# Retuned phase schedule around routing, top-k and the first expert weights, with some work moved between engines and the expert-phase PSUM pools reordered

A Trainium2 kernel in Tile, reviewed for correctness before it was run.

## The reference

~~~python
import jax, jax.numpy as jnp
from jax import lax
import numpy as np
D_MODEL = 1024
BATCH = 1
SEQ = 512
DEPTH = 1
DEC_BATCH = 1
DEC_SEQ = 1024
PAST_LEN = 128
CONV_W = D_MODEL // 2
POOL_W = D_MODEL // 2
N_POOL_GROUPS = 4
POOL_GC = POOL_W // N_POOL_GROUPS
POOL_WINDOWS = (2, 4, 8, 16)
KERNEL_SIZE = 31
IN_COLS = 2 * CONV_W + POOL_W
N_EXPERTS = 16
CAPACITY_FACTOR = 2
D_EXPERT = 2 * D_MODEL
PLE_DIM = 256
EPS = 1e-6
kernel_name = "hybrid_conv_pool_ec_encoder"
def rmsnorm(x, g):
    xf = x.astype(jnp.float32)
    y = xf * lax.rsqrt(jnp.mean(xf * xf, axis=-1, keepdims=True) + EPS)
    return (y * g.astype(jnp.float32)).astype(x.dtype)
def layernorm(x, g, b):
    xf = x.astype(jnp.float32)
    mu = jnp.mean(xf, axis=-1, keepdims=True)
    var = jnp.mean(jnp.square(xf - mu), axis=-1, keepdims=True)
    y = (xf - mu) * lax.rsqrt(var + EPS)
    return (y * g.astype(jnp.float32) + b.astype(jnp.float32)).astype(x.dtype)
def conv_module(za, zg, conv_k, conv_b, ln_g, ln_b):
    u = za * jax.nn.sigmoid(zg)
    pad = KERNEL_SIZE // 2
    u = lax.conv_general_dilated(u, conv_k.astype(u.dtype), window_strides=(1,),
                                 padding=[(pad, pad)],
                                 dimension_numbers=("NWC", "WIO", "NWC"),
                                 feature_group_count=CONV_W)
    u = u + conv_b
    u = layernorm(u, ln_g, ln_b)
    return jax.nn.silu(u)
def centred_mean_minus_self(u, w):
    L = u.shape[1]
    uf = u.astype(jnp.float32)
    c = jnp.cumsum(uf, axis=1)
    c = jnp.concatenate([jnp.zeros_like(c[:, :1]), c], axis=1)
    t = jnp.arange(L)
    lo = jnp.maximum(t - w // 2, 0)
    hi = jnp.minimum(t + w // 2 - 1, L - 1)
    s = jnp.take(c, hi + 1, axis=1) - jnp.take(c, lo, axis=1)
    cnt = (hi - lo + 1).astype(jnp.float32)[None, :, None]
    return (s / cnt - uf).astype(u.dtype)
def pool_module(zp, pool_w, pool_scale):
    B, L, _ = zp.shape
    zg = zp.reshape(B, L, N_POOL_GROUPS, POOL_GC)
    pooled = jnp.stack([centred_mean_minus_self(zg[:, :, g], POOL_WINDOWS[g])
                        for g in range(N_POOL_GROUPS)], axis=2)
    y = jnp.einsum("blgc,gcd->blgd", pooled, pool_w) * pool_scale
    return y.reshape(B, L, POOL_W)
def expert_choice_moe(h, w_router, w_gate, w_up, w_down):
    B, L, D = h.shape
    n_tok = B * L
    t = h.reshape(n_tok, D)
    probs = jax.nn.softmax((t @ w_router).astype(jnp.float32), axis=-1)
    cap = CAPACITY_FACTOR * n_tok // N_EXPERTS
    gates, idx = lax.top_k(probs.T, cap)
    xe = jnp.take(t, idx, axis=0)
    a = jnp.einsum("ecd,edf->ecf", xe, w_gate)
    b = jnp.einsum("ecd,edf->ecf", xe, w_up)
    ye = jnp.einsum("ecf,efd->ecd", jax.nn.silu(a) * b, w_down)
    ye = ye * gates[..., None].astype(ye.dtype)
    out = jnp.zeros_like(t).at[idx.reshape(-1)].add(ye.reshape(-1, D))
    return out.reshape(B, L, D)
def run_trunk(x, p, norm1_g, w_in, conv_k, conv_b, conv_ln_g, conv_ln_b, pool_w, pool_scale,
              w_out, norm2_g, w_router, w_gate, w_up, w_down, w_ple, w_pg, b_pg, final_g):
    for i in range(DEPTH):
        h = rmsnorm(x, norm1_g[i])
        z = h @ w_in[i]
        za = z[..., :CONV_W]
        zg = z[..., CONV_W:2 * CONV_W]
        zp = z[..., 2 * CONV_W:]
        yc = conv_module(za, zg, conv_k[i], conv_b[i], conv_ln_g[i], conv_ln_b[i])
        yp = pool_module(zp, pool_w[i], pool_scale[i])
        x = x + jnp.concatenate([yc, yp], axis=-1) @ w_out[i]
        x = x + expert_choice_moe(rmsnorm(x, norm2_g[i]), w_router[i], w_gate[i], w_up[i], w_down[i])
        gate = jax.nn.sigmoid(x @ w_pg[i] + b_pg[i])
        x = x + gate * (p[i] @ w_ple[i])
    return rmsnorm(x, final_g)
def setup_inputs(seed: int = 0) -> dict:
    key = jax.random.key(seed)
    ks = jax.random.split(key, 24)
    f = jnp.float32
    nrm = lambda k, shape, scale: jax.random.normal(k, shape, f) * scale
    return {
        "x_prompt": nrm(ks[0], (BATCH, SEQ, D_MODEL), 1.0),
        "x_sample": nrm(ks[1], (DEC_BATCH, DEC_SEQ, D_MODEL), 1.0),
        "p_prompt": nrm(ks[2], (DEPTH, BATCH, SEQ, PLE_DIM), 1.0),
        "p_sample": nrm(ks[3], (DEPTH, DEC_BATCH, DEC_SEQ, PLE_DIM), 1.0),
        "norm1_g": 1.0 + nrm(ks[4], (DEPTH, D_MODEL), 0.02),
        "w_in": nrm(ks[5], (DEPTH, D_MODEL, IN_COLS), D_MODEL ** -0.5),
        "conv_k": nrm(ks[6], (DEPTH, KERNEL_SIZE, 1, CONV_W), KERNEL_SIZE ** -0.5),
        "conv_b": nrm(ks[7], (DEPTH, CONV_W), 0.02),
        "conv_ln_g": 1.0 + nrm(ks[8], (DEPTH, CONV_W), 0.02),
        "conv_ln_b": nrm(ks[9], (DEPTH, CONV_W), 0.02),
        "pool_w": nrm(ks[10], (DEPTH, N_POOL_GROUPS, POOL_GC, POOL_GC), POOL_GC ** -0.5),
        "pool_scale": 1.0 + nrm(ks[11], (DEPTH, N_POOL_GROUPS, POOL_GC), 0.1),
        "w_out": nrm(ks[12], (DEPTH, D_MODEL, D_MODEL), D_MODEL ** -0.5),
        "norm2_g": 1.0 + nrm(ks[13], (DEPTH, D_MODEL), 0.02),
        "w_router": nrm(ks[14], (DEPTH, D_MODEL, N_EXPERTS), D_MODEL ** -0.5),
        "w_gate": nrm(ks[15], (DEPTH, N_EXPERTS, D_MODEL, D_EXPERT), D_MODEL ** -0.5),
        "w_up": nrm(ks[16], (DEPTH, N_EXPERTS, D_MODEL, D_EXPERT), D_MODEL ** -0.5),
        "w_down": nrm(ks[17], (DEPTH, N_EXPERTS, D_EXPERT, D_MODEL), D_EXPERT ** -0.5),
        "w_ple": nrm(ks[18], (DEPTH, PLE_DIM, D_MODEL), PLE_DIM ** -0.5),
        "w_pg": nrm(ks[19], (DEPTH, D_MODEL, D_MODEL), D_MODEL ** -0.5),
        "b_pg": nrm(ks[20], (DEPTH, D_MODEL), 0.02),
        "final_g": 1.0 + nrm(ks[21], (D_MODEL,), 0.02),
    }
def reference(x_prompt, x_sample, p_prompt, p_sample, norm1_g, w_in, conv_k, conv_b, conv_ln_g,
              conv_ln_b, pool_w, pool_scale, w_out, norm2_g, w_router, w_gate, w_up, w_down,
              w_ple, w_pg, b_pg, final_g):
    y_prompt = run_trunk(x_prompt, p_prompt, norm1_g, w_in, conv_k, conv_b, conv_ln_g, conv_ln_b,
                         pool_w, pool_scale, w_out, norm2_g, w_router, w_gate, w_up, w_down,
                         w_ple, w_pg, b_pg, final_g)
    y_sample = run_trunk(x_sample, p_sample, norm1_g, w_in, conv_k, conv_b, conv_ln_g, conv_ln_b,
                         pool_w, pool_scale, w_out, norm2_g, w_router, w_gate, w_up, w_down,
                         w_ple, w_pg, b_pg, final_g)
    return (y_prompt, y_sample)
_drawn_inputs = setup_inputs
def setup_inputs(seed=0):
    import zlib
    import numpy as np
    out = dict(_drawn_inputs(seed))
    spreads = {}
    factors = {'norm1_g': 3.583,
     'conv_b': 3.83,
     'conv_ln_g': 5.438,
     'conv_ln_b': 6.709,
     'norm2_g': 4.704,
     'b_pg': 200.0,
     'final_g': 20.769}
    for name, (base, spread) in spreads.items():
        noise = np.random.default_rng([zlib.crc32(name.encode()), seed]).standard_normal(out[name].shape)
        drawn = base * np.exp(spread * noise) if base else spread * noise
        out[name] = __import__('jax').numpy.asarray(drawn.astype(out[name].dtype))
    for name, factor in factors.items():
        out[name] = (out[name] * factor).astype(out[name].dtype)
    return out
~~~

## The kernel before

This version passed the check below.

Parts that the change does not touch are left out, as marked.

~~~python
from contextlib import ExitStack
import concourse.bass as bass
from concourse import mybir
from concourse._compat import with_exitstack
F32 = mybir.dt.float32
F32R = mybir.dt.float32r
BF16 = mybir.dt.bfloat16
I32 = mybir.dt.int32
U32 = mybir.dt.uint32
AF = mybir.ActivationFunctionType
OP = mybir.AluOpType
AX = mybir.AxisListType
PSUM = bass.MemoryType.PSUM
SBUF = bass.MemoryType.SB
P = 128
D = 1024
KD = D // P
LP, LS = 512, 1024
T = LP + LS
CW = 512
KS = 31
NE = 16
FE = 2048
KF = FE // P
CP, CS = 64, 128
PLE = 256
EPS = 1e-6
NQ4 = 4
KP = 4 * NQ4
@with_exitstack
def encoder(ctx: ExitStack, tc, xp, xs_, pp, ps_, norm1_g, w_in, conv_k, conv_b, ln_g, ln_b, pool_w,
            pool_scale, w_out, norm2_g, w_router, w_gate, w_up, w_down, w_ple, w_pg, b_pg, final_g,
            yp, ys):
    nc = tc.nc
    ctx.enter_context(tc.manual_schedule())
    yT_d = tc.dram_tile([KD, P, T], F32, name="yT_d")
    acc_d = {"s": tc.dram_tile([LS, D], F32, name="acc_s"), "p": tc.dram_tile([LP, D], F32, name="acc_p")}
# ... lines 38 to 48 left out
    lft, rgt = ExitStack(), ExitStack()
    ctx.enter_context(lft)
    ctx.enter_context(rgt)
    def lpool(name, bufs, st=None):
        return (st or lft).enter_context(tc.tile_pool(name=name, bufs=bufs, side="left"))
    def rpool(name, bufs, st=None):
        return (st or rgt).enter_context(tc.tile_pool(name=name, bufs=bufs, side="right"))
    const = rpool("const", 1)
    small = rpool("small", 4)
    ident = const.tile([P, P], F32, name="ident")
    anti_s = const.tile([P, P], F32, name="anti_s")
    anti_p = const.tile([P, P], F32, name="anti_p")
    icnt = const.tile([P, 2, 4, 8], F32, name="icnt")
    nc.gpsimd.memset(icnt, 1.0)
    for g in range(4):
        h = 1 << g
        for i in range(h):
            nc.gpsimd.memset(icnt[:, 0, g, i:i + 1], 1.0 / (i + h))
        for i in range(h - 1):
            nc.gpsimd.memset(icnt[:, 1, g, i:i + 1], 1.0 / (2 * h - 1 - i))
    vT = const.tile([P, 32], F32, name="vT")
    kT = const.tile([P, 4, 32], F32, name="kT")
    g1T, g2T, cbT = vT[:, 0:8], vT[:, 8:16], vT[:, 16:20]
    lgT, lbT, psT = vT[:, 20:24], vT[:, 24:28], vT[:, 28:32]
    wr = const.tile([P, KD, NE], F32, name="wr")
    sel = const.tile([P, NE], F32, name="sel")
    idx_s = const.tile([P, NE], I32, name="idx_s")
    idx_p = const.tile([P, NE], I32, name="idx_p")
    idx_pp = const.tile([P, NE // 2], I32, name="idx_pp")
    gt_s = const.tile([P, NE], F32, name="gt_s")
    gt_p = const.tile([P, NE], F32, name="gt_p")
# ... lines 80 to 83 left out
    BLK = [LP, LP + 512, 0]
    OUT0 = [LP, LP + 496, 0]
    OUTN = [496, 528, 512]
    ROW = [LP + i * P for i in range(8)] + [i * P for i in range(4)]
    LN = [(0, 2), (2, 1), (3, 2), (5, 2), (7, 1), (8, 2), (10, 2)]
    ps_stack = ExitStack()
    ctx.enter_context(ps_stack)
    ps_z = ps_stack.enter_context(tc.tile_pool(name="psZ", bufs=5, space=PSUM))
    ps_ab = ExitStack()
    ctx.enter_context(ps_ab)
    ps_a = ps_ab.enter_context(tc.tile_pool(name="psA", bufs=1, space=PSUM))
    ps_m = ps_ab.enter_context(tc.tile_pool(name="psM", bufs=1, space=PSUM))
    wbig = lpool("wbig", 8)
    xTp = lpool("xT", 2)
    lf2 = ExitStack()
    ctx.enter_context(lf2)
    stg = lpool("stg", 4, lf2)
    lnp = lpool("ln", 1, lf2)
    ra = ExitStack()
    ctx.enter_context(ra)
    up = rpool("u", 2, ra)
    gp = rpool("gp", 2, ra)
# ... lines 106 to 108 left out
    jp = a1.tile([P, P], I32, name="jp")
    nc.gpsimd.iota(jp, pattern=[[1, P]], base=0, channel_multiplier=-1)
    nc.vector.tensor_scalar(ident, jp, 0.0, None, op0=OP.is_equal)
    def newton(v, y, n, eng):
        t = small.tile([P, 4], F32, name="nw_t")[:, :n]
        for _ in range(3):
            if n == 1 and eng is nc.vector:
                eng.scalar_tensor_tensor(t, y, v, y, op0=OP.mult, op1=OP.mult)
            else:
                eng.tensor_mul(t, y, y)
                eng.tensor_mul(t, t, v)
            eng.tensor_scalar(t, t, -0.5, 1.5, op0=OP.mult, op1=OP.add)
            eng.tensor_mul(y, y, t)
    def seed(v, n):
        si = small.tile([P, 4], F32, name="nw_i")[:, :n]
        y = small.tile([P, 4], F32, name="nw_y")[:, :n]
        nc.vector.tensor_scalar(si.bitcast(I32), v.bitcast(I32), 1, None, op0=OP.logical_shift_right)
        nc.vector.tensor_scalar(y.bitcast(I32), si.bitcast(I32), -1.0, float(0x5F3759DF), op0=OP.mult, op1=OP.add)
        return y
    XR, SSQ, RS = {}, {}, {}
    def x_load(t):
        if t in (2, 3):
            if t == 2:
                XR["23"] = gp.tile([P, 2, D], F32, name="u4", bufs=1)
            XR[t] = XR["23"][:, t - 2, :]
        else:
            XR[t] = stg.tile([P, D], F32, name="st")
        nc.sync.dma_start(XR[t], xrow(ROW[t], P))
    def x_sq(t, w):
        if t % w == 0:
            SSQ["x"] = small.tile([P, 4], F32, name="xsq")
        junk = a1.tile([P, D], BF16, name="junk")
        nc.scalar.activation(junk, XR[t], AF.Square, accum_out=SSQ["x"][:, t % w:t % w + 1])
    def x_rs(t, w, eng=nc.vector):
        v = SSQ.pop("x")[:, :w]
        nc.vector.tensor_scalar(v, v, 1.0 / D, EPS, op0=OP.mult, op1=OP.add)
        y = seed(v, w)
        newton(v, y, w, eng)
        for i in range(w):
            RS[t + i] = y[:, i:i + 1]
    def x_scale(t):
        if t < 4:
            nc.vector.tensor_scalar(XR[t], XR[t], RS.pop(t), None, op0=OP.mult)
        else:
            nc.scalar.activation(XR[t], XR[t], AF.Copy, scale=RS.pop(t))
    xTh, xTl = {}, {}
    def x_T(t, between=None):
        x = XR.pop(t)
        h, i = divmod(t, 2)
        if i == 0:
            xTh[h] = xTp.tile([P, KD, 256], F32R, name="xTh")
            xTl[h] = xTp.tile([P, KD, 256], F32R, name="xTl")
        for q in range(2):
            pt = ps_z.tile([P, 4, P], F32, name="pz")
# ... lines 163 to 170 left out
    WI, WRAW = {}, {}
    def wi_load(n):
        c, j = divmod(n, 3)
        if n % 4 < 2:
            WRAW[n] = lnp.tile([P, KD, P], F32, name=("lb", "sq")[n % 4])
        else:
            WRAW[n] = stg.tile([P, KD, P], F32, name="st")
        f = (4 + c, c, 8 + c)[j]
        nc.sync.dma_start(WRAW[n], w_in[0, :, f * P:(f + 1) * P].rearrange("(k p) n -> p k n", p=P))
    def wi_mul(n):
        nc.vector.tensor_mul(WRAW[n], WRAW[n], g1T[:, :, None].to_broadcast([P, KD, P]))
    def wi_hi(n):
        c, j = divmod(n, 3)
        if c not in WI:
            WI[c] = (wbig.tile([P, KD, 3 * P], F32R, name="wb"), wbig.tile([P, KD, 3 * P], F32R, name="wb"))
# ... lines 186 to 191 left out
    vraw = a1.tile([32, P], F32, name="vraw")
# ... lines 193 to 200 left out
    vraw2 = a1.tile([24, P], F32, name="vraw2")
    kraw = a1.tile([KS, CW], F32, name="pl")
# ... lines 203 to 206 left out
    pw = gp.tile([P, 544], F32, name="ws")[:, :512].rearrange("p (g d) -> p g d", g=4)
    nc.sync.dma_start(pw, pool_w[0].rearrange("g c d -> c g d"))
    nc.sync.dma_start(wr, w_router[0].rearrange("(k p) e -> p k e", p=P))
    pv = ps_m.tile([P, 512], F32, name="pm")
    nc.tensor.transpose(pv[:, 0:8], vraw[:8, :], ident[:8, :8])
    nc.vector.tensor_copy(g1T, pv[:, 0:8])
    def params():
        pv = ps_m.tile([P, 512], F32, name="pm")
# ... lines 215 to 242 left out
    diag = a1.tile([P, 4, 4, NQ4, 32], F32, name="diag")
    pwh = a1.tile([P, 4, P], F32R, name="pwh")
    pwl = a1.tile([P, 4, P], F32R, name="pwl")
    KS4 = {}
    def kshift():
        pk = ps_m.tile([P, 512], F32, name="pm")
# ... lines 249 to 253 left out
        t = KS4["t"] = yo.tile([P, 528], F32, name="yc")
# ... lines 255 to 263 left out
    def consts3():
        jq = a1.tile([P, P], I32, name="jp")
        nc.gpsimd.iota(jq, pattern=[[1, P]], base=0, channel_multiplier=1)
        jr = a1.tile([P, P], F32, name="vraw")
        nc.vector.tensor_scalar(anti_s, jq, 127.0, None, op0=OP.is_equal)
# ... lines 269 to 272 left out
        for k in range(KD):
            nc.vector.tensor_scalar(wr[:, k, :], wr[:, k, :], g2T[:, k:k + 1], None, op0=OP.mult)
    uhalo = a1.tile([P, 4, 31], F32, name="uhalo")
    zhalo = a1.tile([P, 4, 24], F32, name="zhalo")
    UOFF = [15, 31, 15]
    ZOFF = [8, 24, 8]
    U, Z, PZ = {}, {}, {}
    def z_mm(b, c, h, mid, job, it):
        hh = 2 * b + h
        pz = ps_z.tile([P, 2, 256], F32, name="pz")
        wh, wl = WI[c]
        for j in (0, 1, 2):
# ... lines 285 to 288 left out
            if j == 2:
                pq = ps_z.tile([P, 2, 256], F32, name="pz")
# ... lines 291 to 299 left out
    def z_out(b, c, h):
        if h == 0:
            U[b, c] = up.tile([P, 560], F32, name="u")
            Z[b, c] = zpp.tile([P, 544], F32, name="z")
# ... lines 304 to 313 left out
        sg = gp.tile([P, 256], F32, name="sg")
        nc.scalar.activation(sg, pz[:, 0, :], AF.Sigmoid)
        nc.vector.tensor_mul(U[b, c][:, UOFF[b] + h * 256:UOFF[b] + (h + 1) * 256], pz[:, 1, :], sg)
        nc.scalar.activation(Z[b, c][:, ZOFF[b] + h * 256:ZOFF[b] + (h + 1) * 256], pq[:, 0, :], AF.Copy)
# ... lines 318 to 324 left out
    CUT_V = (KP, KP + 7, KP + 11, KS)
# ... lines 326 to 328 left out
    def u_shift(b, c):
        w = min(OUTN[b], 512) + KP - 4
        U4[b, c] = gp.tile([P, 4, 524], F32, name="u4", bufs=1)
# ... lines 332 to 334 left out
    def taps_pe(b, c):
        u = U4.pop((b, c))
        m = min(OUTN[b], 512)
        pt = PT[b, c] = ps_z.tile([P, 512], F32, name="pz")
# ... lines 339 to 342 left out
    def taps_out(b, c):
        m = min(OUTN[b], 512)
        pt = PT[b, c]
        yc = PT[b, c] = yo.tile([P, 528], F32, name="yc")
        nc.scalar.activation(yc[:, :m], pt[:, :m], AF.Identity, bias=cbT[:, c:c + 1])
    def taps(b, c, part):
        n = OUTN[b]
        u, acc = U[b, c], ACC[b, c]
        for s in range(CUT_V[part], CUT_V[part + 1]):
            if s == KP:
                nc.vector.tensor_scalar(acc[:, :n], u[:, s:s + n], kT[:, c, s:s + 1], None, op0=OP.mult)
            else:
                nc.vector.scalar_tensor_tensor(acc[:, :n], u[:, s:s + n], kT[:, c, s:s + 1], acc[:, :n],
                                               op0=OP.mult, op1=OP.add)
        if part == 1 and n > 512:
            for s in range(KP):
                nc.vector.scalar_tensor_tensor(acc[:, 512:n], u[:, s + 512:s + n], kT[:, c, s:s + 1], acc[:, 512:n],
                                               op0=OP.mult, op1=OP.add)
    def conv0(b, c):
        n = OUTN[b]
# ... lines 363 to 366 left out
        for j in range(c + 1):
            m -= 1 << j
            s2 = gp.tile([P, 544], F32, name="ws")
            nc.gpsimd.tensor_add(s2[:, :m], s[:, 0:m], s[:, (1 << j):(1 << j) + m])
            s = s2
        ACC[b, c] = ps_a.tile([P, 1024], F32, name="acc")
        taps(b, c, 0)
        o = 8 - hf
        pl = a1.tile([P, 528], F32, name="pl")
        nc.vector.scalar_tensor_tensor(pl[:, :n], s[:, o:o + n], 1.0 / w, z[:, 8:8 + n],
                                       op0=OP.mult, op1=OP.subtract)
        if b != 1:
            e = small.tile([P, 8], F32, name="edge")
            nc.vector.tensor_mul(e[:, :hf], s[:, o:o + hf], icnt[:, 0, c, :hf])
            nc.vector.tensor_sub(pl[:, :hf], e[:, :hf], z[:, 8:8 + hf])
        if b != 0 and hf > 1:
            e = small.tile([P, 8], F32, name="edge")
# ... lines 384 to 387 left out
    def conv1(b, c):
        n = OUTN[b]
        pl = PL[b, c]
        plh = a1.tile([P, 528], F32R, name="plh")
        pll = a1.tile([P, 528], F32R, name="pll")
# ... lines 393 to 399 left out
    def conv_out(b, c):
# ... lines 401 to 405 left out
        if n > m:
            nc.vector.tensor_scalar(yc[:, m:n], acc[:, m:n], cbT[:, c:c + 1], None, op0=OP.add)
        nc.gpsimd.dma_start(yT_d[c, :, OUT0[b]:OUT0[b] + n], yc[:, :n])
    def pool_mm(b, c, room=None):
        plh, pll = PL.pop((b, c))
        yq = gp.tile([P, 544], F32, name="ws")
        n = OUTN[b]
        pm = ps_m.tile([P, 512], F32, name="pm")
# ... lines 414 to 420 left out
    def ln_steps(q):
        t0, nt = LN[q]
        r0, n = ROW[t0], nt * P
        lb = lnp.tile([P, 4, 256], F32, name="lb")
# ... lines 425 to 427 left out
        xn = lnp.tile([P, 1024], F32, name="sq")
        st = small.tile([P, 2, 8], F32, name="ln_st")
        for t in range(nt):
            px = ps_z.tile([P, 512], F32, name="pz")
# ... lines 432 to 438 left out
        v = small.tile([P, 2], F32, name="ln_v")[:, :nt]
        nc.vector.tensor_scalar(v, st[:, :nt, 1], EPS, None, op0=OP.add)
        r = seed(v, nt)
        newton(v, r, nt, nc.gpsimd)
        nb = small.tile([P, 2], F32, name="ln_nb")[:, :nt]
        nc.gpsimd.tensor_mul(nb, st[:, :nt, 0], r)
        nc.gpsimd.tensor_scalar(nb, nb, -1.0, 0.0, op0=OP.mult, op1=OP.add)
        yield
        for t in range(nt):
# ... lines 448 to 450 left out
        po = [ps_z.tile([P, 2, 256], F32, name="pz") for _ in range(2)]
# ... lines 452 to 456 left out
        for c in range(4):
            x = po[c // 2][:, c % 2, :n]
            nc.scalar.activation(sg[:, c, :n], x, AF.Sigmoid, scale=lgT[:, c:c + 1], bias=lbT[:, c:c + 1])
            nc.scalar.activation(lb[:, c, :n], x, AF.Identity, scale=lgT[:, c:c + 1], bias=lbT[:, c:c + 1])
            if c == 1:
                yield
        nc.vector.tensor_mul(lb[:, :, :n], lb[:, :, :n], sg[:, :, :n])
        nc.gpsimd.dma_start(src, lb[:, :, :n])
        yield
    YR = {}
    def y_load(h):
        r0 = ROW[2 * h]
        YR[h] = [stg.tile([P, 4, 256], F32, name="st") for _ in range(2)]
        for j, t in enumerate(YR[h]):
            nc.sync.dma_start(t, yT_d[4 * j:4 * j + 4, :, r0:r0 + 256].rearrange("k p t -> p k t"))
    def y_prep(h):
        xTh[6 + h] = xTp.tile([P, KD, 256], F32R, name="xTh")
        xTl[6 + h] = xTp.tile([P, KD, 256], F32R, name="xTl")
        for j, t in enumerate(YR.pop(h)):
            a, l = xTh[6 + h][:, 4 * j:4 * j + 4, :], xTl[6 + h][:, 4 * j:4 * j + 4, :]
            nc.scalar.activation(a, t, AF.Copy)
            nc.vector.tensor_sub(l, t, a.bitcast(F32))
    WO, WOR = {}, {}
    def wo_load(k):
        WOR[k] = stg.tile([P, D], F32, name="st")
        nc.sync.dma_start(WOR[k], w_out[0, k * P:(k + 1) * P, :])
    def wo_split(k):
        if k % 3 == 0:
            WO[k // 3] = (wbig.tile([P, 3, D], F32R, name="wb"), wbig.tile([P, 3, D], F32R, name="wb"))
        h, l = WO[k // 3][0][:, k % 3, :], WO[k // 3][1][:, k % 3, :]
        r = WOR.pop(k)
        nc.scalar.activation(h, r, AF.Copy)
        nc.vector.tensor_sub(l, r, h.bitcast(F32))
    LATER = (4, 5, 6, 7, 10, 11)
    X, O, HT, LG, PR, RR = {}, {}, {}, {}, {}, {}
    rows = []
    def row(j):
        return rows[j // 3][:, j % 3, :]
    def h2_row(i):
        return row(4 + i % 2)
    def w_load(i):
        X[i] = row(i % 4)
        nc.sync.dma_start(X[i], xrow(ROW[i], P))
    def w_mm(i, n, part):
        h, tt = divmod(i, 2)
        yh, yl = xTh[6 + h], xTl[6 + h]
        if part == 0:
            O[i, n] = ps_z.tile([P, 512], F32, name="pz")
        o = O[i, n]
# ... lines 506 to 515 left out
    def x1_sq(i, c=slice(0, D)):
        if i not in SSQ:
            SSQ[i] = small.tile([P, 2], F32, name="ssq")
# ... lines 519 to 521 left out
    def x1_rs(i):
        v = small.tile([P, 1], F32, name="rr_v")
        q = SSQ.pop(i)
        if i == 11:
            nc.vector.tensor_add(q[:, 0:1], q[:, 0:1], q[:, 1:2])
        nc.vector.tensor_scalar(v, q[:, 0:1], 1.0 / D, EPS, op0=OP.mult, op1=OP.add)
        y = seed(v, 1)
        newton(v, y, 1, nc.vector if i == 11 else nc.gpsimd)
        r = small.tile([P, 1], F32, name="rr")
        nc.gpsimd.tensor_copy(r, y)
        RR[i] = r
    def x1_T(i, n):
        if n == 0:
            HT[i] = htp.tile([P, KD, P], F32, name="x1T")
        pt = ps_t.tile([P, 4, P], F32, name="pt")
# ... lines 537 to 544 left out
    def route(i):
        ht = HT.pop(i)
        if not LG:
            LG["t"] = ps_s.tile([P, 512], F32, name="sm")
            nc.vector.memset(LG["t"][:, P:3 * P], 0.0)
        lp = LG["t"][:, P * (1 + i % 2):P * (2 + i % 2)]
        for kk in range(2):
            for j in range(4):
                k = 4 * kk + j
                nc.tensor.matmul(lp[32 * j:32 * j + NE, :], wr[:, k, :], ht[:, k, :], start=(kk == 0), stop=(kk == 1),
                                 skip_group_check=True)
        LG[i, "p"] = ht[:, 0, :]
        nc.scalar.activation(LG[i, "p"], lp, AF.Copy)
    def route_sum(i):
        LG[i] = LG["t"][:, i % 4 * NE:(i % 4 + 1) * NE]
        nc.tensor.matmul(LG[i], LG.pop((i, "p")), sel, start=True, stop=True)
    def softmax(i):
        pl, r = LG.pop(i), RR[i]
        nm = small.tile([P, 1], F32, name="nm")
        nc.vector.tensor_reduce(nm, pl, axis=AX.X, op=OP.max, negate=True)
        nc.vector.tensor_mul(nm, nm, r)
        pr = prb[:, i % 2, 32:48] if i in LATER else small.tile([P, NE], F32, name="pr")
        sm = small.tile([P, 1], F32, name="sum")
        nc.scalar.activation(pr, pl, AF.Exp, bias=nm, scale=r, accum_out=sm)
        nc.vector.reciprocal(sm, sm)
        nc.vector.tensor_scalar(pr, pr, sm, None, op0=OP.mult)
        PR[i] = pr
    def probs_T(i):
        pr = PR.pop(i)
        pt = ps_t.tile([P, 512], F32, name="pt")
        o, j = (prS, i % 4) if i < 8 else (prP, i % 2)
        c = slice(j * P, (j + 1) * P)
        if i in LATER:
            nc.tensor.transpose(pt[:48, :P], prb[:, i % 2, :], ident)
            nc.scalar.activation(o[32:48, c], pt[32:48, :P], AF.Copy)
        else:
            nc.tensor.transpose(pt[:NE, :P], pr, ident)
# ... lines 582 to 594 left out
    SA = {}
    def merge_T(key, f):
        pt = ps_t.tile([P, 512], F32, name="pt")
        for v in range(2):
            nc.tensor.transpose(pt[:, v * 48:(v + 1) * 48], f[:, v, :], ident[:48, :48])
        SA[key] = small.tile([P, 2, 48], F32, name="mrg")
        nc.vector.tensor_copy(SA[key], pt[:, :96].rearrange("p (v n) -> p v n", v=2))
    def merge(key, split, anti, gt, ix):
        sa = SA.pop(key)
        pr = ps_t.tile([P, 512], F32, name="pt")
# ... lines 605 to 607 left out
        m = small.tile([P, NE], F32, name="mrm")
        d = small.tile([P, NE], F32, name="mrd")
# ... lines 610 to 615 left out
    XG = {}
    def gather(e, parts="sp"):
        if e >= NE:
            return
        for g, ix in (("s", idx_s[:, e:e + 1]), ("p", idx_pp[:, e // 2:e // 2 + 1])):
            if g in parts and (g == "s" or e % 2 == 0):
                XG[e, g] = xep.tile([P, D], F32, name="xg_" + g)
                nc.gpsimd.indirect_dma_start(out=XG[e, g], out_offset=None, in_=h2_d[g],
                                             in_offset=bass.IndirectOffsetOnAxis(ap=ix, axis=0))
    def pair_idx():
        nc.vector.tensor_copy(idx_pp[:CP, :], idx_p[:CP, 0::2])
        nc.vector.tensor_copy(idx_pp[CP:, :], idx_p[CP:, 1::2])
    XT = {}
    XW = CP + CS + CP
    def own(e):
        return (0, CP, 0) if e % 2 == 0 else (CP, 0, CS)
    def turn(e, q, psum):
        if e >= NE:
            return
        if q == 0:
            if e % 2 == 0:
                XT[e] = (xep.tile([P, KD, 2, XW], F32R, name="xTe"), xep.tile([P, KD, XW], BF16, name="xTb"))
# ... lines 638 to 649 left out
        for j, k in enumerate(ks):
            nc.scalar.activation(xT[:, k, 0, cols], pt[:, j, cols], AF.Copy, scale=g2T[:, k:k + 1])
            nc.vector.scalar_tensor_tensor(xT[:, k, 1, cols], pt[:, j, cols], g2T[:, k:k + 1],
                                           xT[:, k, 0, cols].bitcast(F32), op0=OP.mult, op1=OP.subtract)
        xh, o = xT[:, 2 * q:2 * q + 2, 0, cols].bitcast(F32), xb[:, 2 * q:2 * q + 2, cols]
        if e == 0:
            nc.gpsimd.tensor_copy(o, xh)
        else:
            nc.scalar.activation(o, xh, AF.Copy)
# ... lines 659 to 662 left out
    def turn0(q):
        turn(0, q, lambda: ps_t.tile([P, 512], F32, name="pt").rearrange("p (j c) -> p j c", j=2))
    YL, YP = [20, 22], [23]
    LN_AT = {}
# ... lines 667 to 763 left out
    NU = len(units)
    QS = [(u, q) for u in range(NU) for q in range(4)]
    NQ = len(QS)
    RAW, HL = {}, {}
    def load(u, pieces=range(4)):
# ... lines 769 to 771 left out
        if 0 in pieces:
            RAW[u] = rawp.tile([P, KF, 512] if down else [P, KD, D], F32, name="raw")
# ... lines 774 to 778 left out
    def split_hi(qi):
# ... lines 780 to 792 left out
        h = hlp.tile(shape, F32R, name="wh")
        nc.scalar.activation(h, src, AF.Copy)
        HL[qi] = (h, src, shape)
    def split_lo(qi):
# ... lines 797 to 800 left out
        l = hlp2.tile(shape, BF16, name="wl")
        nc.vector.tensor_sub(l, src, h.bitcast(F32))
        HL[qi] = (h, l)
        if q == 3:
            RAW.pop(u)
            load(u + 2)
    PT2, WPL = {}, {}
    pep = None
    def ple_load():
# ... lines 810 to 812 left out
        WPL["r"] = pep.tile([P, 2, D], F32, name="wp")
        nc.sync.dma_start(WPL["r"], w_ple[0].rearrange("(k p) n -> p k n", p=P))
        WPL["p"] = xep.tile([P, 12, PLE], F32, name="xTe")
        nc.sync.dma_start(WPL["p"][:, 0:4, :], pp[0, 0].rearrange("(t p) c -> p t c", p=P))
        nc.sync.dma_start(WPL["p"][:, 4:12, :], ps_[0, 0].rearrange("(t p) c -> p t c", p=P))
    def ple_split():
        WPL["h"] = pep.tile([P, 2, D], F32R, name="wph")
        WPL["l"] = pep.tile([P, 2, D], F32R, name="wpl")
        nc.scalar.activation(WPL["h"], WPL["r"], AF.Copy)
        nc.gpsimd.tensor_sub(WPL["l"], WPL["r"], WPL["h"].bitcast(F32))
        WPL["o"] = pep.tile([P, 2, D], F32, name="wp")
    def ple_T(i):
        pt = ps_t.tile([P, 4, P], F32, name="pt")
        for k in range(2):
            nc.tensor.transpose(pt[:, k, :], WPL["p"][:, i, k * P:(k + 1) * P], ident)
        ph = pep.tile([P, 2, P], F32R, name="ph", bufs=3)
        pl = pep.tile([P, 2, P], F32R, name="pl", bufs=3)
        nc.scalar.activation(ph, pt[:, 0:2, :], AF.Copy)
        px = WPL["p"][:, i, :].rearrange("p (k t) -> p k t", k=2)
        nc.scalar.activation(px, pt[:, 0:2, :], AF.Copy)
        nc.gpsimd.tensor_sub(pl, px, ph.bitcast(F32))
        PT2[i] = (ph, pl)
    def ple_mm(i, n):
        ph, pl = PT2[i]
        c = slice(n * 512, (n + 1) * 512)
        o = PT2[i, n] = ps_z.tile([P, 512], F32, name="pz")
# ... lines 839 to 851 left out
    AT = {}
    def at(g, f, *a):
        AT.setdefault(g, []).append((f, a))
    rb, rp, lpo = ExitStack(), ExitStack(), ExitStack()
    ctx.enter_context(lpo)
    def open_b():
        nonlocal ps_t, ps_s, htp, tkp, xep, prb, prS, prP
        ra.close()
        ps_ab.close()
        ps_t = ps_ab.enter_context(tc.tile_pool(name="psT", bufs=2, space=PSUM))
        ps_s = ps_ab.enter_context(tc.tile_pool(name="psS", bufs=1, space=PSUM))
        xep = rpool("xe", 1)
        rgt.enter_context(rb)
        htp = rpool("ht", 2, rb)
        tkp = rpool("tk", 1, rb)
        rgt.enter_context(rp)
        prb = tkp.tile([P, 2, 48], F32, name="prb")
        prS = tkp.tile([48, 512], F32, name="prS")
        prP = tkp.tile([48, 256], F32, name="prP")
        nc.gpsimd.memset(prb, 0.0)
        nc.gpsimd.memset(prS, 0.0)
        nc.gpsimd.memset(prP, 0.0)
    LISTS = []
    def list_add(name):
        pr, cap = (prS, CS) if name == "s" else (prP, CP)
        f = tkp.tile([48, 2, P], F32, name="f" + name)
        ind = tkp.tile([48, P], U32, name="i" + name)
        LISTS.append((topk_steps(pr, f, ind, cap), name))
        FL[name] = f
    FL = {}
    credit = [0.0]
    def topk(budget, seg):
        credit[0] = credit[0] + budget if LISTS else 0.0
        while credit[0] > 0 and LISTS:
            g, name = LISTS[0]
            cost = next(g, None)
            if cost is not None:
                credit[0] -= cost
                continue
            LISTS.pop(0)
            if name == "s":
                at(seg + 3, merge_T, "s", FL["s"])
                at(seg + 5, merge, "s", 512, anti_s, gt_s, idx_s)
                at(seg + 5, gather, 0, "s")
            else:
                at(seg + 1, merge_T, "p", FL["p"])
                at(seg + 2, merge, "p", 256, anti_p, gt_p, idx_p)
                at(seg + 2, pair_idx)
                at(seg + 2, gather, 0, "p")
    def weights():
        nonlocal hlp, hlp2, rawp
        lft.close()
        hlp = lpool("hl", 4)
        hlp2 = lpool("hl2", 6)
        rawp = lpool("raw", 2)
        WPL["o2"] = lpool("po", 1, lpo).tile([P, 2, D], F32, name="wo2")
    OB = 14
    for i in range(12):
        a = 4 * i
        at(a + 1, x1_half, i, 0)
        at(a + 3, x1_half, i, 1)
        t = max(a + 2, OB + 2 * i)
        at(t, x1_T, i, 0)
        if i < 11:
            at(a + 3, x1_sq, i)
            at(max(a + 5, t + 1), x1_T, i, 1)
            at(a + 5, x1_rs, i)
        else:
            at(a + 1, x1_sq, i, slice(0, 512))
            at(a + 3, x1_sq, i, slice(512, D))
            at(a + 4, x1_T, i, 1)
            at(a + 4, x1_rs, i)
        at(max(a + 5, t + 2), route, i)
        at(max(a + 5, t + 2) + 1, route_sum, i)
        at(max(a + 6, t + 3), softmax, i)
        at(max(a + 7, t + 1), h2_out, i)
        if i < 8:
            at(max(a + 12, t + 1), w_load, i + 4)
        at(t + 5 if i not in (7, 11) else a + 7 + i // 11, probs_T, i)
        if i == 7:
            at(a + 7, list_add, "s")
        elif i == 11:
            at(a + 8, list_add, "p")
    for g, f, a in ((-1, conv_out, (2, 2)), (-1, u_shift, (2, 3)), (4, taps_pe, (2, 3)), (0, conv0, (2, 3)), (5, pool_mm, (2, 2)),
                    (6, conv1, (2, 3)), (8, conv2, (2, 3)), (8, conv_out, (2, 3)), (6, pool_mm, (2, 3)), (10, open_b, ()),
                    (5, y_load, (2,)), (11, y_prep, (2,)), (14, y_load, (3,)), (20, y_prep, (3,)),
                    (24, y_load, (4,)), (25, y_prep, (4,)), (28, y_load, (5,)), (33, y_prep, (5,)),
                    (33, ple_load, ()), (41, ple_split, ()), (50, weights, ()),
                    (62, split_hi, (0,)), (64, split_lo, (0,)), (64, split_hi, (1,)), (66, split_lo, (1,)),
                    (79, split_hi, (2,)),
                    (68, turn0, (0,)), (69, turn0, (1,)), (68, turn0, (2,)), (70, turn0, (3,))):
        at(g, f, *a)
    for q, steps in ((3, (0, -1)), (4, (4, 10, 6, 6, 10, 10)),
                     (5, (15, 13, 14, 14, 16, 16)), (6, (17, 22, 25, 21, 24, 23))):
        for g in steps:
            at(g, next, lns[q])
    for i in range(12):
        at(43 + i if i < 3 else 43 + 2 * i, ple_T, i)
        at(49 + 2 * i, ple_out, i)
    for q in range(8):
        at((52, 58, 55, 52, 62, 64, 68, 97)[q], load, q // 4, (q % 4,))
    z_out(2, 3, 1)
    conv2(2, 2)
    y_prep(1)
    rows += [wbig.tile([P, 3, D], F32, name="wb") for _ in range(2)]
    for i in range(4):
        w_load(i)
    seg = -1
    while seg < 72 or LISTS or seg <= max(AT, default=0):
        if 0 <= seg < 48:
            w_mm(seg // 4, seg % 4 // 2, seg % 2)
        elif 48 <= seg < 72:
            ple_mm(*divmod(seg - 48, 2))
        for f, a in AT.pop(seg, []):
            f(*a)
        topk(2.35 if seg < 48 else 1.25, seg)
        seg += 1
    ps_ab.close()
    ps_stack.close()
    lpo.close()
    rp.close()
    rb.close()
    X2, XTT = {}, {}
    xtp = None
    def t_T(i, q, pt):
        for k in range(4):
            d = 4 * q + k
            nc.tensor.transpose(pt[:, k, :], X2[i][:, d * P:(d + 1) * P], ident)
    def t_split(i, q, pt):
        if xtp is None:
            if "x" not in XTT:
                XTT["x"] = (xep.tile([P, 2, 2, 4, P], F32R, name="xTe"), xep.tile([P, 2, 4, P], BF16, name="xTb"))
            XTT[i, q] = h, l, b = XTT["x"][0][:, i, 0], XTT["x"][0][:, i, 1], XTT["x"][1][:, i]
        else:
            XTT[i, q] = h, l, b = (xtp.tile([P, 4, P], F32R, name="x2h"), xtp.tile([P, 4, P], F32R, name="x2l"),
                                   xtp.tile([P, 4, P], BF16, name="x2b"))
        nc.scalar.activation(h, pt, AF.Copy)
        nc.vector.tensor_sub(l, pt, h.bitcast(F32))
        nc.scalar.activation(b, h.bitcast(F32), AF.Copy)
    def x2_load(i, c):
        X2[i] = rx[:, 2 * (i % 8):2 * (i % 8) + 2, :].rearrange("p a b -> p (a b)")
        nc.sync.dma_start(X2[i][:, c], rows_of(acc_d, ROW[i], P)[:, c])
    with ExitStack() as sc:
        hep = rpool("he", 1, sc)
        ev = rpool("ev", 2, sc)
        ev1 = rpool("ev1", 1, sc)
        ps_g = sc.enter_context(tc.tile_pool(name="psG", bufs=2, space=PSUM))
        ps_d = sc.enter_context(tc.tile_pool(name="psD", bufs=1, space=PSUM))
        hT = None
        sil = None
        S = Pp = None
        def gu_mm(e, qi):
            h, l = HL.pop(qi)
            xT, xb = XT[e]
            pg = ps_g.tile([P, 2, 512], F32, name="pg")
            c = slice(own(e)[0], own(e)[0] + 192)
            for f in range(2):
                for k in range(KD):
                    nc.tensor.matmul(pg[:, f, 0:384].rearrange("p (a t) -> p a t", a=2), h[:, k, f * P:(f + 1) * P],
                                     xT[:, k, :, c], start=(k == 0), stop=False)
            for f in range(2):
                for k in range(KD):
                    nc.tensor.matmul(pg[:, f, 0:192], l[:, k, f * P:(f + 1) * P], xb[:, k, c],
                                     start=False, stop=(k == KD - 1))
            return pg
        WL = []
        def h_cols(e):
            return (128, 0) if e % 2 == 0 else (0, 128)
        def down_mm(e, hf, q, qi):
            nonlocal S, Pp
            h, l = HL.pop(qi)
            if hf == 0 and q == 0:
                S = ps_d.tile([P, 2, 512], F32, name="S")
                Pp = ps_d.tile([P, 2, 512], F32, name="Pp")
# ... lines 1026 to 1054 left out
        LA = 3
        def gu_out(kind, e, hf, q, pg, between):
            nonlocal hT, sil
            f0 = 8 * hf + 2 * q
            t = ev.tile([P, 2, 192], F32, name="t")
            nc.scalar.activation(t, pg[:, :, 192:384], AF.Copy)
            nc.vector.tensor_add(t, pg[:, :, 0:192], t)
            sg = ev.tile([P, 2, 192], F32, name="sg")
            if kind == "g":
                between()
                if q == 0:
                    sil = ev1.tile([P, KD, 192], F32, name="sil")
                nc.scalar.activation(sg, t, AF.Sigmoid)
                nc.vector.tensor_mul(sil[:, 2 * q:2 * q + 2, :], t, sg)
            else:
                if hf == 0 and q == 0:
                    hT = (hep.tile([P, KF, 384], F32R, name="hT"), hep.tile([P, KF, 192], BF16, name="hTb"))
                nc.vector.tensor_mul(sg, t, sil[:, 2 * q:2 * q + 2, :])
                last = hf == 1 and q == 3
                if not last:
                    between()
                hh = hT[0][:, f0:f0 + 2, :]
# ... lines 1077 to 1084 left out
        YT = []
        def down_out(e, hf, q, between):
# ... lines 1087 to 1089 left out
            if hf == 0 or e < NE - 1:
                YE[0] = ev1.tile([P, D], F32, name="ye_s")
                YE[1] = ev1.tile([CP, D], F32, name="ye_p")
# ... lines 1093 to 1095 left out
            for n in cs:
                t = ev1.tile([CP, 512], F32, name="yt")
                nc.scalar.activation(t, Pp[CP:, n, :], AF.Copy, scale=gt_p[CP:, e:e + 1])
                nc.vector.scalar_tensor_tensor(YE[1][:, n * 512:(n + 1) * 512], Pp[:CP, n, :], gt_p[:CP, e:e + 1], t,
                                               op0=OP.mult, op1=OP.add)
            c = slice(cs[0] * 512, (cs[-1] + 1) * 512)
            for g, src, ix in (("s", YE[0], idx_s[:, e:e + 1]), ("p", YE[1], idx_p[:CP, e:e + 1])):
                nc.gpsimd.indirect_dma_start(out=acc_d[g], out_offset=bass.IndirectOffsetOnAxis(ap=ix, axis=0),
                                             in_=src[:, c], in_offset=None, element_offset=c.start,
                                             compute_op=OP.add)
        YE = {}
        late = None
        for qi in range(NQ - 4):
# ... lines 1109 to 1118 left out
            elif kind == "d":
                if qi == NQ - 5:
                    pt = ps_g.tile([P, 2, 512], F32, name="pg")
# ... lines 1122 to 1127 left out
            if late:
                late(between)
            elif not (kind == "d" and hf == 0 and q == 0):
                between()
            late = nxt
            if qi == NQ - 6:
                rx = rawp.tile([P, KF, 512], F32, name="raw")
                for i in range(2):
                    x2_load(i, slice(0, 512))
            if kind == "d" and 1 <= 4 * hf + q <= 4:
                turn(e + 1, 4 * hf + q - 1, lambda: ps_g.tile([P, 2, 512], F32, name="pg"))
# ... lines 1139 to 1144 left out
    with ExitStack() as sd:
# ... lines 1146 to 1149 left out
        ps_o = sd.enter_context(tc.tile_pool(name="psO2", bufs=4, space=PSUM))
        ps_t = sd.enter_context(tc.tile_pool(name="psT3", bufs=4, space=PSUM))
        PL, DONE, O = {}, [], {}
# ... lines 1153 to 1155 left out
        def p_load(i):
            if i < 12:
                PL[i] = rows.tile([P, D], F32, name="pl2")
                nc.sync.dma_start(PL[i], ple_d[ROW[i]:ROW[i] + P, :])
        def t_turn(i, qs):
            if i < 12:
                for q in qs:
                    pt = ps_t.tile([P, 4, P], F32, name="pt3")
                    t_T(i, q, pt)
                    t_split(i, q, pt)
        def t_mm(i, n, c, ks):
            if ks[0] == 0:
                O[i, n] = ps_o.tile([P, 512], F32, name="po2")[:, :c.stop - c.start]
# ... lines 1169 to 1176 left out
        def t_out(i, x2, r):
            if i < 10:
                nc.vector.scalar_tensor_tensor(x2, x2, r, fg, op0=OP.mult, op1=OP.mult)
            else:
                nc.scalar.activation(x2, x2, AF.Copy, scale=r)
# ... lines 1182 to 1184 left out
        bpg = cst.tile([P, D], F32, name="bpg")
        fg = cst.tile([P, D], F32, name="fg")
# ... lines 1187 to 1195 left out
        for i in range(12):
# ... lines 1197 to 1200 left out
            ssq = small.tile([P, 3], F32, name="ssq2")
            for n in range(len(cuts) - 1):
# ... lines 1203 to 1208 left out
                g = tmp.tile([P, 512], F32, name="g")[:, :m]
                nc.vector.tensor_add(g, o, bpg[:, c])
                nc.scalar.activation(g, g, AF.Sigmoid)
                nc.vector.tensor_mul(g, g, pl[:, c])
                nc.vector.tensor_add(x2[:, c], x2[:, c], g)
# ... lines 1214 to 1218 left out
            v = small.tile([P, 1], F32, name="ssq")
            nc.vector.tensor_reduce(v, ssq[:, :len(cuts) - 1], axis=AX.X, op=OP.add)
            nc.vector.tensor_scalar(v, v, 1.0 / D, EPS, op0=OP.mult, op1=OP.add)
            r = seed(v, 1)
            newton(v, r, 1, nc.gpsimd if i < 11 else nc.vector)
            if i < 11:
                DONE.append((i, x2, r))
                if i == 10:
                    nc.vector.tensor_mul(x2, x2, fg)
            else:
                nc.scalar.activation(x2[:, 0:512], x2[:, 0:512], AF.Copy, scale=r)
                nc.vector.scalar_tensor_tensor(x2[:, 768:], x2[:, 768:], r, fg[:, 768:], op0=OP.mult, op1=OP.mult)
                nc.vector.tensor_scalar(x2[:, 512:768], x2[:, 512:768], r, None, op0=OP.mult)
                nc.scalar.dma_start(yrow(ROW[i], P)[:, 0:512], x2[:, 0:512])
                nc.sync.dma_start(yrow(ROW[i], P)[:, 512:], x2[:, 512:])
_INS = ["x_prompt", "x_sample", "p_prompt", "p_sample", "norm1_g", "w_in", "conv_k", "conv_b", "conv_ln_g",
        "conv_ln_b", "pool_w", "pool_scale", "w_out", "norm2_g", "w_router", "w_gate", "w_up", "w_down",
        "w_ple", "w_pg", "b_pg", "final_g"]
_OUTS = [((1, LP, D), "float32"), ((1, LS, D), "float32")]
def kernel(**inputs):
# ... lines 1239 to 1245 left out
    for name in _INS:
        a = _np.ascontiguousarray(inputs[name])
        arrays[f"in_{name}_dram"] = a
        args.append(nc.dram_tensor(f"in_{name}_dram", a.shape, _mybir.dt.from_np(a.dtype), kind="ExternalInput").ap())
    for i, (shape, dtype) in enumerate(_OUTS):
        dt = _mybir.dt.from_np(_np.dtype(dtype))
        args.append(nc.dram_tensor(f"out_{i}_dram", shape, dt, kind="ExternalOutput").ap())
# ... lines 1253 to 1257 left out
~~~

## The change

The change shortens the hand-over from the router and PLE phase to the expert phase. The first weight pieces load earlier, the top-k gets a larger budget per segment, and expert 0 is turned one quarter per segment from segment 67. The low half of the `w_out` split moves to GpSimd, and a dummy Sigmoid activation loads its table ahead of the first gate. The expert PSUM pools swap places, so the gate matmuls' pool lies mostly on the banks of `psT` and `psS` rather than on those that the PLE matmuls use.

~~~diff
--- before.py
+++ after.py
@@ -485,9 +485,9 @@
             WO[k // 3] = (wbig.tile([P, 3, D], F32R, name="wb"), wbig.tile([P, 3, D], F32R, name="wb"))
         h, l = WO[k // 3][0][:, k % 3, :], WO[k // 3][1][:, k % 3, :]
         r = WOR.pop(k)
         nc.scalar.activation(h, r, AF.Copy)
-        nc.vector.tensor_sub(l, r, h.bitcast(F32))
+        nc.gpsimd.tensor_sub(l, r, h.bitcast(F32))
     LATER = (4, 5, 6, 7, 10, 11)
     X, O, HT, LG, PR, RR = {}, {}, {}, {}, {}, {}
     rows = []
     def row(j):
@@ -561,9 +561,9 @@
     def softmax(i):
         pl, r = LG.pop(i), RR[i]
         nm = small.tile([P, 1], F32, name="nm")
         nc.vector.tensor_reduce(nm, pl, axis=AX.X, op=OP.max, negate=True)
-        nc.vector.tensor_mul(nm, nm, r)
+        nc.vector.tensor_scalar(nm, nm, r, None, op0=OP.mult)
         pr = prb[:, i % 2, 32:48] if i in LATER else small.tile([P, NE], F32, name="pr")
         sm = small.tile([P, 1], F32, name="sum")
         nc.scalar.activation(pr, pl, AF.Exp, bias=nm, scale=r, accum_out=sm)
         nc.vector.reciprocal(sm, sm)
@@ -904,8 +904,11 @@
         hlp = lpool("hl", 4)
         hlp2 = lpool("hl2", 6)
         rawp = lpool("raw", 2)
         WPL["o2"] = lpool("po", 1, lpo).tile([P, 2, D], F32, name="wo2")
+    def sig_table():
+        t = small.tile([P, 1], F32, name="nm")
+        nc.scalar.activation(t, g1T[:, 0:1], AF.Sigmoid)
     OB = 14
     for i in range(12):
         a = 4 * i
         at(a + 1, x1_half, i, 0)
@@ -926,9 +929,9 @@
         at(max(a + 6, t + 3), softmax, i)
         at(max(a + 7, t + 1), h2_out, i)
         if i < 8:
             at(max(a + 12, t + 1), w_load, i + 4)
-        at(t + 5 if i not in (7, 11) else a + 7 + i // 11, probs_T, i)
+        at(t + 5 if i < 7 else a + 8 if i > 7 else a + 7, probs_T, i)
         if i == 7:
             at(a + 7, list_add, "s")
         elif i == 11:
             at(a + 8, list_add, "p")
@@ -938,9 +941,10 @@
                     (24, y_load, (4,)), (25, y_prep, (4,)), (28, y_load, (5,)), (33, y_prep, (5,)),
                     (33, ple_load, ()), (41, ple_split, ()), (50, weights, ()),
                     (62, split_hi, (0,)), (64, split_lo, (0,)), (64, split_hi, (1,)), (66, split_lo, (1,)),
                     (79, split_hi, (2,)),
-                    (68, turn0, (0,)), (69, turn0, (1,)), (68, turn0, (2,)), (70, turn0, (3,))):
+                    (67, turn0, (0,)), (68, turn0, (1,)), (69, turn0, (2,)), (70, turn0, (3,)),
+                    (56, sig_table, ())):
         at(g, f, *a)
     for q, steps in ((3, (0, -1)), (4, (4, 10, 6, 6, 10, 10)),
                      (5, (15, 13, 14, 14, 16, 16)), (6, (17, 22, 25, 21, 24, 23))):
         for g in steps:
@@ -948,9 +952,9 @@
     for i in range(12):
         at(43 + i if i < 3 else 43 + 2 * i, ple_T, i)
         at(49 + 2 * i, ple_out, i)
     for q in range(8):
-        at((52, 58, 55, 52, 62, 64, 68, 97)[q], load, q // 4, (q % 4,))
+        at((50, 57, 53, 52, 60, 62, 66, 97)[q], load, q // 4, (q % 4,))
     z_out(2, 3, 1)
     conv2(2, 2)
     y_prep(1)
     rows += [wbig.tile([P, 3, D], F32, name="wb") for _ in range(2)]
@@ -963,9 +967,9 @@
         elif 48 <= seg < 72:
             ple_mm(*divmod(seg - 48, 2))
         for f, a in AT.pop(seg, []):
             f(*a)
-        topk(2.35 if seg < 48 else 1.25, seg)
+        topk(2.9 if seg < 48 else 1.25, seg)
         seg += 1
     ps_ab.close()
     ps_stack.close()
     lpo.close()
@@ -994,10 +998,10 @@
     with ExitStack() as sc:
         hep = rpool("he", 1, sc)
         ev = rpool("ev", 2, sc)
         ev1 = rpool("ev1", 1, sc)
+        ps_d = sc.enter_context(tc.tile_pool(name="psD", bufs=1, space=PSUM))
         ps_g = sc.enter_context(tc.tile_pool(name="psG", bufs=2, space=PSUM))
-        ps_d = sc.enter_context(tc.tile_pool(name="psD", bufs=1, space=PSUM))
         hT = None
         sil = None
         S = Pp = None
         def gu_mm(e, qi):
~~~

## The check

The check is the build for the chip, then a run in the instruction-level simulator with its race detector on. The run must end, and the outputs must be finite and agree with the reference within bounds. The ways it can end:

A. it passes
B. a data race: two accesses to the same memory (SBUF, PSUM or DRAM) that nothing orders, a PSUM bank conflict among them
C. a semaphore race: a wait that different increments can meet, or an increment or clear that is not ordered with a wait and can change what the wait sees
D. deadlock or hang: instructions wait on each other for ever, whether the build finds the cycle, the simulator stops, or the run times out
E. NaN or inf turns up in an output or on the way
F. wrong values: finite, but they differ from the reference by more than the check allows
G. a read of memory that was never written or still holds another tile's data, or an access out of bounds
H. the build refuses the kernel: no space, an operand or instruction that the hardware rules do not allow, or a check of the builder such as low-precision accumulation
I. the chip stops the program with an error

## The review, before the run

**Weight loads against the closed left pools (least trusted).** `weights()` runs at segment 50 and closes `wbig` and `xT`. `load(0, (0,))` moves from 52 to 50. It is registered after `weights`, so `rawp` exists by then.

However, `h2_out(11)` runs at max(44+7, 47) = 51. It uses `h2_row(11)`, which is `row(5)`, and `X[11]`, which is `row(3)`. Both lie in the second `rows` tile, in `wbig`.

- `wbig` is 8 × 12288 B. If the rows hold the last two slots, they span 73728–98304.
- `hl` takes 32768 B and `hl2` 24576 B, so the first `raw` slot spans 57344–90112 and covers `row(3)`.
- The load is therefore traced before the last user of bytes it replaces. At 52 it was traced after.

A tile's release depends on all its accessors. The old version already used these rows after the pool closed and passed, so the load should simply wait. It becomes a cycle only if the stores in `h2_out` also sit on the sync queue behind that load. Those lines are not shown. The visible intermediate stores (`yT_d` in `conv_out` and `ln_steps`) go through GpSimd.

The other pieces run at 52, 53 and 57, and unit 1 starts at 60. All of these follow segment 51.

**Turn of expert 0.** `XT[0]` takes tag `xTe` (one buffer), which `WPL["p"]` holds until `ple_T(11)` at 43+22 = 65. `turn0(0)` at 67 is later, so this is safe. The quarters now run 0, 1, 2, 3, so the one that allocates `XT` is still first and quarter 3 is still last.

The "p" gather must be traced before 67. List "p" is added at 52 with 1.25 per segment. Eight rounds over 256 columns cost roughly 8 to 10 units if the costs are microseconds. It then ends near 59, and the gather comes two segments later, near 61.

**Top-k budget.** Raising 2.35 to 2.9 only ends list "s" sooner. It starts at 35, after `probs_T(7)` in the same segment. `merge_T`, `merge` and `gather` are placed at later segments relative to the finish, so none targets a segment already popped. `h2_out(7)` is at 35, before the gather from `h2_d["s"]`.

**probs_T.** Tiles 8, 9 and 10 move from 39, 43, 47 to 40, 44, 48; tiles 7 and 11 stay at 35 and 52. The `pr` tag has four buffers. `prb[:, 0]` is written by `softmax(10)` at 46 and read at 48, with no later writer. `list_add("p")` is registered after `probs_T(11)`.

**PSUM pools.** `S` and `Pp` are two banks each, and `pg` is two banks twice, so the total is still 8. `ps_d` now covers banks 0–3 (old psZ). `ps_g` covers 4–7 (psZ slot 4, psT, psS). Every earlier user is traced before both pools open. The shown gate/up matmuls set `start` on the first k of each bank, so stale written-bits do not matter. At the tail, psO2 now follows `S`/`Pp` and psT3 follows `pg`; the last down evacuation appears to precede them.

**wo_split on GpSimd.** All three operands are in SBUF and elementwise. `ple_split` already does a GpSimd subtract from F32 into an F32R tile, so the build accepts the form. Tile orders it before `w_mm`.

**softmax.** `tensor_scalar(nm, nm, r, None, op0=OP.mult)` is the same product with `r` as a [P, 1] scalar, a form used just below for `sm`.

**sig_table.** It writes a fresh `nm` tile from `g1T` in the open `const` pool, after the last `softmax` at 50. Nothing reads the result. The later PLE copies do not depend on which table is loaded: the Trainium skill's page on ScalarE activation LUTs says copy is in every set.

**Numerics.** No precision changes; only engines and order move.

Chances: A 0.72, B 0.05, C 0.01, D 0.11, E 0.01, F 0.03, G 0.03, H 0.03, I 0.01.

Forecast: A

## The result

The version deadlocked.

~~~text
DeadlockException: Deadlock detected!
Tile pz_5593 (needed by I-5594, InstMatmult from kernel.py::840) is waiting for a slot of tag 'pz' (without tag= or offset=, a tile's tag is its name) of pool 'psZ' (bufs=5); all of that tag's slots are held by pz_5518, pz_5528, pz_5549, pz_5561, pz_5583.
If the tiles on a line above must be live at the same time, raise bufs= for their tag or give some of them another tag.
  line 1257, in kernel: with _tile.TileContext(nc) as tc:
~~~

## The repair

A later version passed the same check. Against the failing version:

~~~diff
--- before.py
+++ after.py
@@ -895,21 +895,21 @@
                 at(seg + 5, gather, 0, "s")
             else:
                 at(seg + 1, merge_T, "p", FL["p"])
                 at(seg + 2, merge, "p", 256, anti_p, gt_p, idx_p)
                 at(seg + 2, pair_idx)
                 at(seg + 2, gather, 0, "p")
     def weights():
         nonlocal hlp, hlp2, rawp
         lft.close()
+        rawp = lpool("raw", 2)
         hlp = lpool("hl", 4)
         hlp2 = lpool("hl2", 6)
-        rawp = lpool("raw", 2)
         WPL["o2"] = lpool("po", 1, lpo).tile([P, 2, D], F32, name="wo2")
     def sig_table():
         t = small.tile([P, 1], F32, name="nm")
         nc.scalar.activation(t, g1T[:, 0:1], AF.Sigmoid)
     OB = 14
     for i in range(12):
         a = 4 * i
         at(a + 1, x1_half, i, 0)
         at(a + 3, x1_half, i, 1)
@@ -947,19 +947,19 @@
         at(g, f, *a)
     for q, steps in ((3, (0, -1)), (4, (4, 10, 6, 6, 10, 10)),
                      (5, (15, 13, 14, 14, 16, 16)), (6, (17, 22, 25, 21, 24, 23))):
         for g in steps:
             at(g, next, lns[q])
     for i in range(12):
         at(43 + i if i < 3 else 43 + 2 * i, ple_T, i)
         at(49 + 2 * i, ple_out, i)
     for q in range(8):
-        at((50, 57, 53, 52, 60, 62, 66, 97)[q], load, q // 4, (q % 4,))
+        at((52, 58, 55, 52, 62, 64, 68, 97)[q], load, q // 4, (q % 4,))
     z_out(2, 3, 1)
     conv2(2, 2)
     y_prep(1)
     rows += [wbig.tile([P, 3, D], F32, name="wb") for _ in range(2)]
     for i in range(4):
         w_load(i)
     seg = -1
     while seg < 72 or LISTS or seg <= max(AT, default=0):
         if 0 <= seg < 48:
~~~

## Which parts matter

Each of these was run through the same check:

- only the part of the repair at lines 904 to 906 (from `hlp = lpool("hl", 4)`) of the failing version: deadlocked, as before
- only the part of the repair at lines 956 to 956 (from `at((50, 57, 53, 52, 60, 62, 66, 97)[q], load, q // 4, (q % 4,))`) of the failing version: passed the check

## Why

**What the message shows.** The waiter is a matmul at line 840. That line lies just after `o = PT2[i, n] = ps_z.tile([P, 512], F32, name="pz")` at line 838, so it belongs to `ple_mm`. Its tile pz_5593 needs a slot of `psZ`, and five earlier `pz` tiles hold all five slots.

In code order the holders come first. Normally `ple_mm` writes the two halves of item i at segments 48+2i and 49+2i, and `ple_out(i)` runs at 49+2i. Five slots are therefore enough as long as `ple_out` keeps pace. Here the readers of five earlier tiles had not finished, so PSUM is where the stall surfaced and not where it began.

**What the runs decide.** Putting line 956 back to `at((52, 58, 55, 52, 62, 64, 68, 97)[q], load, q // 4, (q % 4,))` was enough to pass. Opening `rawp` before `hlp` was not, and alone it deadlocked as before. The cause is therefore that the weight loads stand too early in the order.

**Which entry.** By the printed schedule, the first one. `load(0, (0,))` moved from segment 52 to 50. There it runs just after `weights()`, which calls `lft.close()` and opens `rawp` on the left side, where `wbig` and `xT` stood. `h2_out(11)` is placed at max(44+7, 46+1) = 51. Its body is left out, but it presumably uses `h2_row(11)`, which is `row(5)`, and `X[11]`, which lies in `row(3)`. Both are in the second `rows` tile, taken from `wbig`.

At 52 the load came after that use of `wbig`, the last one the printed schedule shows. At 50 it comes before it. The other moved entries either write a `raw` tile that already exists or come at 60 and later, when no printed use of the closed left pools is still pending.

**The likely chain (inferred; lines left out).**
- The load stands first in code and waits for space from the closed `wbig` pool.
- That space is released only after `h2_out(11)`, which stands later.
- If the load and the store in `h2_out` share an issue queue, the store sits behind the load, which closes the cycle.
- Later stores by `ple_out`, if on that queue, stall too. Its output tile `WPL["o"]` then stays busy, the `pz` tiles are not read out, and `ple_mm` runs out of slots.

The tile numbers fit: the gaps 10, 21, 12, 22, 10 alternate as halves of successive items would.

**What is not settled.** The bodies of `load`, `h2_out` and `ple_out` are left out, so the queues are unproven. What the load waits for is also open. The second `rows` tile takes 12288 bytes of `wbig`. If `wbig` starts the left side and `raw` takes its lowest slot first, `raw` would cover bytes 57344–90112 in the old pool order and 0–32768 in the new one. One such tile cannot overlap both, yet both orders deadlocked. The wait may go by the closed pool rather than by exact bytes.

**The repair.** The schedule line is a cure: the load again follows the last use of the old pool that the schedule shows, so it no longer has to wait on that later use. The pool reorder is not needed for this fault. Everything else in the change was present in the passing run with line 956 alone, and so does not cause the deadlock by itself: GpSimd in `wo_split`, `softmax`, `sig_table`, `probs_T`, the top-k budget, `turn0` and the PSUM swap. Moving only the 50 back to 52 should suffice (not run). By the inferred chain, raising `bufs` on `psZ` would leave the stall in place (not run), and with 5 + 2 + 1 banks in `psZ`, `psT` and `psS` no PSUM bank is free for it.

## On a chip

The build refuses the kernel, so nothing reaches a chip. If the same order were emitted and the inferred chain is right, a queue would wait for an instruction behind it in the same queue, and the kernel would hang. This rests on the inferred cycle and on the Trainium skill's page "Debugging Trainium Hangs", which lists unsatisfiable dependencies among the causes of a hang.

## The review in hindsight

The review found the right place, called it least trusted, and worked out that the load at 50 now precedes `h2_out(11)` at 51. It then let go: "The old version already used these rows after the pool closed and passed, so the load should simply wait."

That precedent does not apply. In the old version the load at 52 came after `h2_out(11)`, so its wait pointed backwards. A pass there says nothing about a wait that points forwards.

For the queue it leaned on "The visible intermediate stores (`yT_d` in `conv_out` and `ln_steps`) go through GpSimd". Those are other functions, and the store in `h2_out` is not printed. The printed row and weight loads (`w_load`, `x2_load`, `wo_load`) all use `nc.sync`, so a shared queue deserved more than 0.11.

Its byte arithmetic for `raw` against `row(3)` does not explain both failures. The run with `rawp` opened first deadlocked too, although under the review's own slot assumption `raw` at 0–65536 would miss rows at 73728–98304.

## What to carry to other kernels

When a load is moved earlier into space that a closed pool gave up, list every remaining use of the old pool's tiles and check that the load still comes after the last one in code order. A wait on something later in the order is a deadlock candidate: trace everything the holder needs and see whether any of it is queued behind the waiter. The tag named in a slot deadlock can be far downstream: here `psZ` ran out, while restoring the schedule of weight loads was enough to pass.
